# A change to a kernel

A Trainium2 kernel in raw Bass. Each change is traced through the code before it is run; then its result is given, and at the end why.

## The inputs

From the reference program:

~~~python
D_MODEL = 2048
BATCH = 1
SEQ = 256
DEPTH = 1
D_MIX = D_MODEL
D_POOL = D_MIX // 2
POOL_WINDOWS = (2, 4, 8, 16)
N_POOL_GROUPS = len(POOL_WINDOWS)
POOL_GROUP = D_POOL // N_POOL_GROUPS
D_ATTN = D_MIX - D_POOL
HEAD_DIM = 128
N_HEADS = D_ATTN // HEAD_DIM
IDX_HEADS = 16
IDX_DIM = 64
TOPK_MAX = 256
Q_BLOCK = 128
D_FF = 5632
CONV_WIDTH = 3
EPS = 1e-6
D_IN = D_POOL + 3 * D_ATTN + IDX_HEADS * IDX_DIM + IDX_DIM + IDX_HEADS
D_MIX_2 = D_MODEL
CONV_W = D_MIX_2 // 2
CONV_GROUPS = 16
GLA_HEADS = 4
GLA_DV = D_MIX_2 - CONV_W
HEAD_V = GLA_DV // GLA_HEADS
GLA_DK = GLA_DV // 2
HEAD_K = GLA_DK // GLA_HEADS
GATE_RANK = 16
GATE_TAU = 16
CHUNK = 64
CONV_K = 3
D_IN_2 = 3 * CONV_W + 2 * GLA_DK + 2 * GLA_DV + GATE_RANK
_drawn_inputs = setup_inputs
def setup_inputs(seed=0):
    out = dict(first_inputs(seed))
    for name, value in second_inputs(seed + 1).items():
        if name != "x":
            out[name + "_2"] = value
    return out
def setup_inputs(seed=0):
    import zlib
    import numpy as np
    out = dict(_drawn_inputs(seed))
    spreads = {}
    factors = {'pool_scale': 4.679,
     'q_norm_g': 8.0,
     'k_norm_g': 8.0,
     'ffn_norm_g': 4.056,
     'conv_b': 8.0,
     'b_mod_2': 4.57,
     'mix_pre_w_2': 13.27,
     'mix_post_w_2': 40.816,
     'gate_w2_2': 2.964,
     'gate_b_2': 200.0,
     'gla_norm_w_2': 200.0,
     'ffn_pre_w_2': 20.405,
     'ffn_post_w_2': 42.136}
    for name, (base, spread) in spreads.items():
        noise = np.random.default_rng([zlib.crc32(name.encode()), seed]).standard_normal(out[name].shape)
        drawn = base * np.exp(spread * noise) if base else spread * noise
        out[name] = jnp.asarray(drawn.astype(out[name].dtype))
    for name, factor in factors.items():
        out[name] = (out[name] * factor).astype(out[name].dtype)
    return out
~~~

## The kernel

This version passes the check below. Parts that the changes do not touch are left out, as marked.

~~~python
from contextlib import ExitStack
import numpy as np
import concourse.bass as bass
from concourse import mybir
F32 = mybir.dt.float32
F32R = mybir.dt.float32r
ALU = mybir.AluOpType
ACT = mybir.ActivationFunctionType
AX_X = mybir.AxisListType.X
P = 128
D = 2048
S = 256
# ... lines 13 to 19 left out
HD = 128
# ... lines 21 to 25 left out
GLA_DV = 256
# ... lines 27 to 31 left out
BLOCK = 512
KC = 4
CHUNK_EL = KC * BLOCK
HALF = CHUNK_EL // 2
RAW_SLOTS = 4
HL_SLOTS = 4
BLOCK_CHUNKS = KT // KC
# ... lines 39 to 46 left out
A_ATTN, A_FFN, A_PSC, A_MPRE, A_FPRE, A_MPOST, A_GB, A_QG, A_KG, A_GLA, A_CW = 0, 16, 32, 40, 56, 72, 88, 92, 93, 94, 96
# ... lines 48 to 119 left out
def two_blocks(nc, consts, x_in, out, w):
    with ExitStack() as ctx:
# ... lines 122 to 124 left out
        def sem(name):
            if name not in sems:
                sems[name] = ctx.enter_context(nc.semaphore(name))
            return sems[name]
        raw = sb("raw", [P, RAW_SLOTS, CHUNK_EL])
# ... lines 130 to 234 left out
        ATTEND = ((0, 0, 0, 4), (1, 0, 1, 5), (0, 1, 0, 5), (1, 1, 2, 6))
        raw_full = [sem(f"raw_full{s}") for s in range(RAW_SLOTS)]
# ... lines 237 to 255 left out
        def halved(name, i0):
            return i0 >= 0 and any(a <= i0 < b and layout == "S" for a, b, layout in RUNS[name])
        def halved_before(name, i0, blk):
            return 2 * sum(halved(n, i) for n in ("in1", "in2") if n <= name for i in range(6 if n < name else i0)) + blk
        HALVED_LOW = {"in1": 10240, "in2": 22016}
        def low_half_block(name, sub):
            return reg(HALVED_LOW[name] + BLOCK * sub, BLOCK).rearrange("p (f s) -> p f s", f=2)
        def run_pairs(eng, name, body):
            for a, b, layout in RUNS[name]:
                if b - a == 1:
                    body(a, a, 0, layout)
                else:
                    with eng.Fori(a, b) as i:
                        body(a, i, i - a, layout)
        def block_end(ph, i0, blk):
            return 2 * (ph.pairs[i0].m0 + 4 * (blk + 1))
        def blocks_before(name):
            return PH[name].pairs[0].b0
        REST = {"in1": rest1, "in2": rest2}
        BEFORE_DOWN = {"down1": PH["up1"].pairs[-1], "down2": PH["up2"].pairs[-1]}
        def down_end(name):
            return 2 * (PH[name].m0 + FT)
        block = ctx.enter_context(nc.Block())
        @block.sync
        def _(sp):
            def slot_free(n, r=0, stride=16):
                if n < RAW_SLOTS:
                    return
                kind, at = ORDER[n - RAW_SLOTS]
                if kind == "g":
                    sp.wait_ge(lo_ready, 2 * (at + 1) + r * stride)
                else:
                    sp.wait_ge(mod_step, at + 1 + r * UNIT_OPS)
# ... lines 289 to 309 stand in the diff
                sp.dma_start(raw[:, n % RAW_SLOTS, :], src).then_inc(raw_full[n % RAW_SLOTS], 16)
            def pairs(name, wt, column, step=0, beside=None):
                ph = PH[name]
                def body(i0, i, r, layout):
                    pair = ph.pairs[i0]
                    for n, kind, at in pair_items(pair):
                        if kind == "g":
                            blk, c = divmod(at - pair.m0, 4)
                            k0 = K_ORDER[name][c] * KC * P
                            src = wt[k0:k0 + KC * P, bass.ds(settled(column(i0, blk) + step * r), BLOCK)]
                            slot_free(n, r)
                            if layout == "S":
                                k0, n0 = c % 2 * 2 * KC * P, column(i0, blk) + S * (c // 2)
                                sp.dma_start(raw[:, n % RAW_SLOTS, :].rearrange("p (k n) -> p k n", k=2 * KC),
                                             wt[k0:k0 + 2 * KC * P, n0:n0 + S].rearrange("(k p) n -> p k n", p=P)).then_inc(
                                                 raw_full[n % RAW_SLOTS], 16)
                                continue
                            load_columns(n, src)
                            if beside and n in beside:
                                beside[n]()
                        else:
                            load_mod(n, at % 4, pair.unit, r)
                run_pairs(sp, name, body)
            def down(name, wt):
                ph = PH[name]
                def load(n, kt, r):
                    src = wt[bass.ds(settled(kt * P), P), :]
                    slot_free(n, r)
                    sp.dma_start(raw[:, n % RAW_SLOTS, :], src).then_inc(raw_full[n % RAW_SLOTS], 16)
                for j in range(4):
                    load(ph.n0 + j, j, 0)
                with sp.Fori(0, (FT - 4) // DOWN_BODY) as r:
# ... lines 342 to 346 left out
            def load_rest(name, wt, c0, cols):
                with nc.allow_non_contiguous_dma(reason="the last few columns of w_in"):
                    sp.dma_start(REST[name].rearrange("p (k n) -> p k n", k=KT),
                                 wt[:, c0:c0 + cols].rearrange("(k p) n -> p k n", p=P)).then_inc(sem(f"rest_{name}"), 16)
            def load_parameters():
# ... lines 352 to 365 left out
                for dst, src in loads:
                    sp.dma_start(dst, src).then_inc(sem("second_params"), 16)
                load_rest("in1", w["w_in"], IN1_REST, IDX_REST)
                sp.dma_start(c_row[:], w["c_2"].rearrange("(o d) -> o d", o=1).partition_broadcast(P)).then_inc(sem("c_loaded"), 16)
            def load_pool():
                sp.wait_ge(w_used, 2 * (PH["in1"].rest + 1))
                sp.dma_start(pool_w, w["pool_w"].rearrange("g (c p) d -> p g c d", p=P)).then_inc(sem("pool_w_loaded"), 16)
            loads = [(con[:, 0:C_LVL], consts[:, 0:C_LVL]),
                     (stage[A_ATTN:A_ATTN + KT, 0, :], w["attn_norm_g"].rearrange("(r p) -> r p", p=P))]
            assert len(loads) == N_FIRST
            for dst, src in loads:
                sp.dma_start(dst, src).then_inc(sem("first_params"), 16)
            pairs("in1", w["w_in"], lambda i, blk: IN1_STARTS[i] + BLOCK * blk, beside={RAW_SLOTS - 1: load_parameters, PH["in1"].pairs[2].n0 + 7: load_pool})
            pairs("out1", w["w_out"], lambda i, blk: 1024 * i + BLOCK * blk)
            pairs("up1", w["w_up"], lambda i, blk: BLOCK * i + F * blk, BLOCK)
            sp.wait_ge(sem("pv_done"), 4)
            sp.dma_start(gate_w2, w["gate_w2_2"]).then_inc(sem("gate_loaded"), 16)
            load_rest("in2", w["w_in_2"], IN2_REST, GATE_RANK)
            down("down1", w["w_down"])
            pairs("in2", w["w_in_2"], lambda i, blk: IN2_STARTS[i] + BLOCK * blk)
            pairs("out2", w["w_out_2"], lambda i, blk: 1024 * i + BLOCK * blk)
            pairs("up2", w["w_up_2"], lambda i, blk: BLOCK * i + F * blk, BLOCK)
            down("down2", w["w_down_2"])
            for t in range(TT):
                for n in range(4):
                    cols = slice(BLOCK * n, BLOCK * (n + 1))
                    sp.wait_ge(sem("x_out"), 4 * t + n + 1)
                    sp.dma_start(out[t * P:(t + 1) * P, cols], x[:, t, cols]).then_inc(sem("stored"), 16)
            sp.wait_ge(sem("stored"), 16 * 4 * TT)
        @block.scalar
        def _(act):
            seq = [0]
            def link(ins):
                seq[0] += 1
                ins.then_inc(sem("act_step"), 1)
# ... lines 401 to 409 stand in the diff
                nc.scalar.activation(w_hi[:, hh % HL_SLOTS, :], raw[:, n % RAW_SLOTS, half * HALF:(half + 1) * HALF], ACT.Copy).then_inc(hi_ready, 1)
            def rest_rounds(name, cols):
                act.wait_ge(sem(f"rest_{name}"), 16)
                n_el = KT * cols // 2
                for half in range(2):
                    hh = 2 * PH[name].rest + half
                    act.wait_ge(w_used, hh - HL_SLOTS + 1)
                    nc.scalar.activation(w_hi[:, hh % HL_SLOTS, 0:n_el], REST[name][:, half * n_el:(half + 1) * n_el],
                                         ACT.Copy).then_inc(hi_ready, 1)
            def lead(name, halves=range(4)):
                for h in halves:
                    round_half(PH[name].m0 + h // 2, h % 2)
            def pairs(name, epi, narrow=0, between=None):
                ph = PH[name]
                def body(i0, i, r, layout):
                    pair = ph.pairs[i0]
                    for c in range(8):
                        if i0 > 0 or c >= {"in1": 4, "in2": 3}.get(name, 2):
                            for half in range(2):
                                round_half(pair.m0 + c, half, r, raw_stride(pair))
                        if c == 1 and halved(name, i0 - 1):
                            low_out_halved(name, i0 - 1, 1, 1)
                        elif c == 1 and i0 > 0:
                            epi(ph, 1, i0 - 1, i - 1, r)
                        if layout == "S" and c in (3, 5, 7):
                            low_out_halved(name, i0, c // 7, c // 2 % 2 == 0)
                        elif c == 5:
                            epi(ph, 0, i0, i, r)
                        if between:
                            between(8 * i0 + c)
                    if narrow and i0 == 0:
                        rest_rounds(name, narrow)
                run_pairs(act, name, body)
            def low_out_halved(name, i0, blk, sub):
                sub = int(sub)
                pair, n = PH[name].pairs[i0], halved_before(name, i0, blk)
                act.wait_ge(w_used, 2 * (pair.m0 + 4 * blk + 2 * (sub + 1)))
                if n:
                    act.wait_ge(sem("halved_first"), n) if sub == 0 else act.wait_ge(epi_done, pair.b0 + blk)
                nc.scalar.activation(low_half_block(name, sub), main(sub).rearrange("p (f l s) -> p f l s", f=2, l=2)[:, :, 1, :],
                                     ACT.Copy).then_inc(sem("halved_low"), 1)
            def last_epi(name, epi):
                i = RUNS[name][-1][1] - 1
                low_out_halved(name, i, 1, 1) if halved(name, i) else epi(PH[name], 1, i, i, 0)
            flat = xt.rearrange("p k s -> p (k s)")
            def square(src, at, total):
                n = src.shape[-1]
                return nc.scalar.activation(flat[:, at:at + n], src, ACT.Square, accum_out=sm(total))
            def square_of_x(p, t, j, cols):
                square(x[:, t, cols], D * t + cols.start, N_SS + 8 * p + 4 * t + j).then_inc(sem(f"sq{p}{t}"), 1)
            def deviation(p, t):
                act.wait_ge(sem("ss_ready"), 2 * p + t + 1)
                nc.scalar.activation(sm(SD + 2 * p + t), sm(SS + 2 * p + t), ACT.Sqrt, bias=sm(EPS_AT), scale=1.0 / D).then_inc(sem("sd_ready"), 1)
            def post_deviation(n):
                act.wait_ge(sem("post_ss"), n + 1)
                nc.scalar.activation(sm(P_SD + n), sm(P_RSTD + n), ACT.Sqrt, bias=sm(EPS_AT), scale=1.0 / D).then_inc(sem("post_sd"), 1)
            def normed_part(p, c):
                act.wait_ge(sem("rstd_ready"), 2 * p + 2)
                cols = slice(BLOCK * c, BLOCK * (c + 1))
# ... lines 469 to 478 stand in the diff
                lead(name, (1,))
                for k in range(1, KT // 2):
                    act.wait_ge(sem("turned"), k + 1)
                    for kk in range(2):
                        kt = 2 * k + kk
                        nc.scalar.activation(xt[:, kt, :], turn_bank(0, k)[:, S * kk:S * (kk + 1)], ACT.Copy,
                                             scale=gain[:, kt:kt + 1]).then_inc(sem("xt_rest"), 1)
                    act.wait_ge(sem("xt_rest"), 2 * k)
                    nc.scalar.activation(a_raw[:, 2 * k:2 * k + 2, 0, :], xt[:, 2 * k:2 * k + 2, :], ACT.Copy).then_inc(act_hi, 1)
                    if k > 1:
                        lead(name, (k,))
            def scaled_hi(k):
                act.wait_ge(sem("xt_scaled"), k + 1)
                nc.scalar.activation(a_hi[:, 2 * k:2 * k + 2, :], xt[:, 2 * k:2 * k + 2, :], ACT.Copy).then_inc(act_hi, 1)
            def norm(p, name, scale, shift=None):
                def evict(k):
                    act.wait_ge(sem("turned"), 8 * p + k + 1)
                    for kk in range(2):
                        kt = 2 * k + kk
                        ins = nc.scalar.activation(xt[:, kt, :], turn_bank(p, k)[:, S * kk:S * (kk + 1)], ACT.Identity,
                                                   bias=shift[:, kt:kt + 1], scale=scale[:, kt:kt + 1])
                    ins.then_inc(sem("xt_act"), 1)
                    act.wait_ge(sem("xt_act"), 4 * (p - 2) + k // 2 + 1)
                normed_part(p, 1)
                for k in range(KT // 2):
                    if shift is None:
                        act.wait_ge(sem("turned"), 8 * p + k + 1)
                        for kk in range(2):
                            kt = 2 * k + kk
                            ins = nc.scalar.activation(a_hi[:, kt, :], turn_bank(p, k)[:, S * kk:S * (kk + 1)], ACT.Copy,
                                                       scale=scale[:, kt:kt + 1])
                    elif k == 0:
# ... lines 511 to 526 left out
            def split_mixed(src, kts):
                for k in kts:
                    at = 2 * (k % 4)
                    nc.scalar.activation(a_hi[:, 2 * k:2 * k + 2, :], src[:, at:at + 2, :], ACT.Copy).then_inc(act_hi, 1)
# ... lines 531 to 545 left out
            def last_tap(q, ph, blk, i0, i, r, tiles):
                layer = q + 1
                dst = (c_gate, c_val)[blk]
# ... lines 549 to 553 left out
                for f in tiles:
                    tap = col[:, last, bass.ds(4 * i + f + FT * blk, 1)]
                    bias = col[:, 3, bass.ds(4 * i + f + FT * blk, 1)] if layer == 1 else 0.0
                    nc.scalar.activation(dst[:, f, :], up_sum[blk][:, f, :], ACT.Identity, bias=bias,
# ... lines 558 to 634 left out
            def qk_out(n):
                dst, wcol = ((kT, colA(A_KG)), (qT, colA(A_QG)))[n // 4]
                b, t = divmod(n % 4, 2)
                act.wait_ge(sem("qk_turned"), n + 1)
                nc.scalar.activation(dst[:, 4 * b:4 * b + 4, t * P:(t + 1) * P], side(n % 4).rearrange("p (h s) -> p h s", h=4),
# ... lines 640 to 648 left out
            def attn_out(n):
                t, hg, b, _ = ATTEND[n]
# ... lines 651 to 719 left out
            def block_sums(at):
                if at in (7, 11, 15):
                    j = (at - 7) // 4
                    act.wait_ge(epi_done, blocks_before("out1") + j + 1)
                    for t in range(TT):
                        square_of_x(1, t, j, slice(BLOCK * j, BLOCK * (j + 1)))
# ... lines 726 to 729 left out
            square_of_x(1, 0, 3, slice(3 * BLOCK, D))
# ... lines 731 to 733 left out
            square_of_x(1, 1, 3, slice(3 * BLOCK, D))
# ... lines 735 to 739 left out
            for t in range(TT):
                for n in range(4):
                    act.wait_ge(sem("x2_new"), 4 * t + n + 1)
                    square_of_x(2, t, n, slice(BLOCK * n, BLOCK * (n + 1)))
# ... lines 744 to 819 left out
            for t in range(TT):
# ... lines 821 to 825 left out
                for n in range(4):
                    act.wait_ge(sem("x3_new"), 4 * t + n + 1)
                    square_of_x(3, t, n, slice(BLOCK * n, BLOCK * (n + 1)))
# ... lines 829 to 851 left out
        def _(dve):
# ... lines 853 to 858 left out
            def low_half(m, half, r=0):
                n, hh = RAW_OF[m], 2 * m + half
                dve.wait_ge(hi_ready, hh + 1 + r * 16)
                v.tensor_tensor(w_lo[:, hh % HL_SLOTS, :], raw[:, n % RAW_SLOTS, half * HALF:(half + 1) * HALF],
                                w_hi[:, hh % HL_SLOTS, :].bitcast(F32), ALU.subtract).then_inc(lo_ready, 1)
            def rest_lows(name, cols):
                n_el = KT * cols // 2
# ... lines 866 to 873 left out
            def mod_chunk(k, r):
                n, c = RAW_OF_MOD[k], k % 4
                dve.wait_ge(raw_full[n % RAW_SLOTS], 16 * (n // RAW_SLOTS + 1) + r * 48)
                rows = raw[:, n % RAW_SLOTS, :]
# ... lines 878 to 926 left out
            def normed(p, t, cols):
                v.tensor_scalar(hn[:, t, cols], x[:, t, cols], sm(RSTD + 2 * p + t), None, ALU.mult).then_inc(sem("hn_dve"), 1)
            HALVES = (slice(0, D // 2), slice(D // 2, D))
            def normed_block(p, c):
                normed(p, 1, slice(BLOCK * c, BLOCK * (c + 1)))
# ... lines 932 to 978 left out
            def split_mixed(name, src, kts, done):
                for n, k in enumerate(kts):
                    at = 2 * (k % 4)
                    dve.wait_ge(act_hi, 8 * FILL[name] + done + n + 1)
                    v.tensor_tensor(a_lo[:, 2 * k:2 * k + 2, :], src[:, at:at + 2, :], a_hi[:, 2 * k:2 * k + 2, :].bitcast(F32),
# ... lines 984 to 1002 left out
            def tap(q, ph, blk, i0, i, r, j):
                row = ((4, 5), (7, 8))[q][j]
                shift = 2 - j
                dst = (c_gate, c_val)[blk]
                n = q * 22 + 2 * i0 + blk
                dve.wait_ge(sem("conv_first" if j else "conv_second"), 4 * n + 4 + 8 * r)
                for f in range(4):
                    ins = v.scalar_tensor_tensor(
                        out=dst[:, f, shift:], in0=up_sum[blk][:, f, 0:S - shift], scalar=col[:, row, bass.ds(4 * i + f + FT * blk, 1)],
                        in1=dst[:, f, shift:], op0=ALU.mult, op1=ALU.add)
                    if j:
                        ins.then_inc(sem("conv_second"), 1)
                    elif f == 3:
# ... lines 1016 to 1042 left out
                            if h == 6 and due:
                                tap(q, *ended, 1)
                        if between:
                            between(8 * i0 + c)
                run_pairs(dve, name, body)
            def down(name, q, up_name):
                ph, up_ph = PH[name], PH[up_name]
                def split_g(j, kt, r):
                    dve.wait_ge(sem("g_hi"), FT * q + j + 1 + DOWN_BODY * r)
                    v.tensor_tensor(a_lo[:, j % 4, :], g[:, bass.ds(kt, 1), :].rearrange("p f s -> p (f s)"),
                                    a_hi[:, j % 4, :].bitcast(F32), ALU.subtract).then_inc(sem("g_split"), 1)
                for j in range(4):
                    split_g(j, j, 0)
                lead(name, range(3))
                up_add(q, up_ph, 1, 10, 10, 0)
                lead(name, range(3, 4))
                tap(q, up_ph, 0, 10, 10, 0, 0)
                for half in range(2):
                    low_half(ph.m0 + 2, half)
                tap(q, up_ph, 1, 10, 10, 0, 1)
                for half in range(2):
                    low_half(ph.m0 + 3, half)
                tap(q, up_ph, 1, 10, 10, 0, 0)
                gated(q, up_ph, 10, 10, 0)
                with dve.Fori(0, (FT - 4) // DOWN_BODY) as r:
                    for n, kind, at in down_items(ph):
                        if kind == "m":
                            mod_chunk(at, r)
                            continue
                        split_g(at - ph.m0, r * DOWN_BODY + (at - ph.m0), r)
                        for half in range(2):
                            low_half(at, half, r)
# ... lines 1075 to 1081 stand in the diff
                first = slice(0, BLOCK)
                dve.wait_ge(sem("turned"), 1)
                for kt in range(2):
                    v.tensor_scalar(xt[:, kt, :], turn_bank(0, 0)[:, S * kt:S * (kt + 1)], gain[:, kt:kt + 1], None,
                                    ALU.mult).then_inc(sem("xt_first"), 1)
                dve.wait_ge(sem("w_first"), 1)
                v.tensor_tensor(w_lo[:, 0, first], raw[:, 0, first], w_hi[:, 0, first].bitcast(F32), ALU.subtract)
                dve.wait_ge(sem("first_hi"), 1)
                v.tensor_tensor(a_raw[:, 0, 1, :], xt[:, 0, :], a_raw[:, 0, 0, :].bitcast(F32), ALU.subtract).then_inc(sem("first_ready"), 1)
                dve.wait_ge(hi_ready, 1)
                v.tensor_tensor(w_lo[:, 0, BLOCK:HALF], raw[:, 0, BLOCK:HALF], w_hi[:, 0, BLOCK:HALF].bitcast(F32),
                                ALU.subtract).then_inc(lo_ready, 1)
                dve.wait_ge(act_hi, 1)
                v.tensor_tensor(a_raw[:, 1, 1, :], xt[:, 1, :], a_raw[:, 1, 0, :].bitcast(F32), ALU.subtract).then_inc(act_ready, 1)
                lead(name, (1,))
                for k in range(1, KT // 2):
                    dve.wait_ge(act_hi, k + 1)
                    v.tensor_tensor(a_raw[:, 2 * k:2 * k + 2, 1, :], xt[:, 2 * k:2 * k + 2, :], a_raw[:, 2 * k:2 * k + 2, 0, :].bitcast(F32),
                                    ALU.subtract).then_inc(act_ready, 1)
                    if k > 1:
                        lead(name, (k,))
                    for n in ((), (), (0, 1), (2, 3), (4,), (5,), (6,), (7,))[k]:
                        square_of_x(n)
                for t in range(TT):
                    mean_square(0, t)
            def rstd_diagonal(t):
                reciprocal(0, t)
                v.tensor_scalar(rstd_diag[:, t, :], ident, sm(RSTD + t), None, ALU.mult).then_inc(sem("diag_ready"), 1)
            def scaled(k):
                dve.wait_ge(sem("rstd_out"), 1)
                v.tensor_tensor(xt[:, 2 * k:2 * k + 2, :], xt[:, 2 * k:2 * k + 2, :], rstd_row.unsqueeze(1).to_broadcast([P, 2, S]),
                                ALU.mult).then_inc(sem("xt_scaled"), 1)
# ... lines 1114 to 1175 left out
            def mixer1(at):
# ... lines 1177 to 1208 left out
                if at in (19, 26):
                    n = (at - 19) // 7
                    dve.wait_ge(sem("qk_sq"), n + 1)
                    src = (kT, qT)[n].rearrange("p h s -> p (h s)").rearrange("p (n d) -> p n d", d=HD)
                    ss = sm(QK_SS + 16 * n, 16)
                    link(v.tensor_reduce(ss, src, AX_X, ALU.add))
# ... lines 1215 to 1233 left out
            cols = slice(3 * BLOCK, D)
            dve.wait_ge(sem("out1_first"), 1)
            v.tensor_tensor(x[:, 0, cols], main(1)[:, 0:BLOCK], x[:, 0, cols], ALU.add).then_inc(sem("x1_new"), 1)
# ... lines 1237 to 1241 left out
            v.tensor_tensor(x[:, 1, cols], main(1)[:, BLOCK:2 * BLOCK], x[:, 1, cols], ALU.add).then_inc(epi_done, 1)
# ... lines 1243 to 1252 left out
            def add_down(t, n):
# ... lines 1254 to 1257 left out
                cols, at = slice(BLOCK * n, BLOCK * (n + 1)), D * t + BLOCK * n
                v.tensor_tensor(x[:, t, cols], ps[:, at:at + BLOCK], x[:, t, cols], ALU.add).then_inc(sem("x2_new"), 1)
# ... lines 1260 to 1412 left out
            def gated_out(t, j, blk):
                cols = slice(BLOCK * j, BLOCK * (j + 1))
                return v.tensor_tensor(y[:, t, cols], main(blk)[:, BLOCK * t:BLOCK * (t + 1)], g_row[:, cols], ALU.mult)
# ... lines 1416 to 1427 left out
            def add_gated(t, n, c):
                cols = slice(BLOCK * c, BLOCK * (c + 1))
                return v.scalar_tensor_tensor(out=x[:, t, cols], in0=y[:, t, cols], scalar=sm(P_RSTD + n), in1=x[:, t, cols],
# ... lines 1431 to 1460 left out
            for t in range(TT):
                for n in range(4):
# ... lines 1463 to 1465 left out
                    cols, at = slice(BLOCK * n, BLOCK * (n + 1)), D * t + BLOCK * n
                    v.tensor_tensor(y[:, t, cols], ps[:, at:at + BLOCK], g_row[:, cols], ALU.mult).then_inc(sem("y_gated"), 1)
# ... lines 1468 to 1472 left out
        def _(pool):
# ... lines 1474 to 1508 left out
        def _(pe):
            mmul = nc.tensor.matmul
            def three(dst, lhs_hi, lhs_lo, rhs_hi, rhs_lo, start, stop):
                mmul(dst, lhs_hi, rhs_hi, start=start, stop=False, skip_group_check=True)
                mmul(dst, lhs_hi, rhs_lo, start=False, stop=False, skip_group_check=True)
                return mmul(dst, lhs_lo, rhs_hi, start=False, stop=stop, skip_group_check=True)
            def rest(name, cols):
                a = a_raw if name == "in1" else a_hl
                for half in range(2):
                    hh = 2 * PH[name].rest + half
                    pe.wait_ge(lo_ready, hh + 1)
                    for kk in range(KT // 2):
                        kt = KT // 2 * half + kk
                        wc = slice(kk * cols, (kk + 1) * cols)
                        mm = three(side(0)[0:cols, 0:S], w_hi[:, hh % HL_SLOTS, wc], w_lo[:, hh % HL_SLOTS, wc], a[:, kt, 0, :],
                                   a[:, kt, 1, :], kt == 0, kt == KT - 1)
                    mm.then_inc(w_used, 1)
            def half_T(dst, hh, kts, first, last, tiles=range(TT), a=None):
                for kk, kt in enumerate(kts):
                    hi, lo = (a_hi[:, kt, :], a_lo[:, kt, :]) if a is None else (a[:, kk, 0, :], a[:, kk, 1, :])
                    for t in tiles:
                        tok = slice(t * P, (t + 1) * P)
                        wc = slice(kk * BLOCK, (kk + 1) * BLOCK)
                        mm = three(dst[:, t * BLOCK:(t + 1) * BLOCK], hi[:, tok], lo[:, tok],
# ... lines 1533 to 1535 left out
            def half_W(dst, hh, kts, first, last):
                a = a_hl if hh >= 16 else a_raw
                for kk, kt in enumerate(kts):
# ... lines 1539 to 1542 left out
                    for ft in range(4):
                        wc = slice(kk * BLOCK + ft * P, kk * BLOCK + (ft + 1) * P)
                        mm = three(dst[:, ft * S:(ft + 1) * S], w_hi[:, hh % HL_SLOTS, wc], w_lo[:, hh % HL_SLOTS, wc],
                                   a[:, kt, 0, :], a[:, kt, 1, :], first and kk == 0 and ft % 2 == 0, last and kk == len(kts) - 1)
                return mm
            def half_M(dst, hh, kts, first, last, r):
                def columns(kk, ft):
                    return slice(kk * BLOCK + ft * P, kk * BLOCK + (ft + 1) * P)
                def rounded():
                    for kk, kt in enumerate(kts):
                        for ft in range(4):
                            mm = mmul(dst[:, BLOCK * ft:BLOCK * (ft + 1)], w_hi[:, hh % HL_SLOTS, columns(kk, ft)],
# ... lines 1555 to 1557 left out
                def remaining():
                    pe.wait_ge(lo_ready, hh + 1 + 16 * r)
                    for kk, kt in enumerate(kts):
                        for ft in range(4):
                            mm = mmul(dst[:, BLOCK * ft + S:BLOCK * (ft + 1)], w_lo[:, hh % HL_SLOTS, columns(kk, ft)], a_hi[:, kt, :],
# ... lines 1563 to 1569 left out
            def half_S(dst, hh, kts, first, last):
                def columns(kk, ft):
                    return slice(kk * S + ft * P, kk * S + (ft + 1) * P)
                def rounded():
                    for kk, kt in enumerate(kts):
                        for ft in range(2):
                            mm = mmul(dst[:, BLOCK * ft:BLOCK * (ft + 1)], w_hi[:, hh % HL_SLOTS, columns(kk, ft)],
                                      a_hl[:, kt, :, :].rearrange("p l s -> p (l s)"), start=first and kk == 0,
                                      stop=last and kk == len(kts) - 1, skip_group_check=True)
                    return mm
                def remaining():
                    pe.wait_ge(lo_ready, hh + 1)
                    for kk, kt in enumerate(kts):
                        for ft in range(2):
                            mm = mmul(dst[:, BLOCK * ft + S:BLOCK * (ft + 1)], w_lo[:, hh % HL_SLOTS, columns(kk, ft)], a_hi[:, kt, :],
                                      start=False, stop=False, skip_group_check=True)
                    return mm
                if hh % 2 == 0:
                    rounded()
                    return remaining()
                remaining()
                return rounded()
            def by_tokens(name, pair):
                for t in range(TT):
                    for c in (2, 3):
                        for half in range(2):
                            hh = 2 * (pair.m0 + 4 + c) + half
                            if t == 0:
                                pe.wait_ge(lo_ready, hh + 1)
                            kts = [KC * K_ORDER[name][c] + 2 * half + kk for kk in range(2)]
                            mm = half_T(main(1), hh, kts, False, c == 3 and half == 1, (t,))
                            if t == 1:
# ... lines 1602 to 1608 stand in the diff
                def body(i0, i, r, layout):
                    pair = ph.pairs[i0]
                    for blk in range(2):
                        b = pair.b0 + blk
                        if layout == "M":
                            n = summed + 2 * i0 + blk
                            if i0 == 0:
                                pe.wait_ge(epi_done, pair.b0)
                            else:
                                pe.wait_ge(sem("up_summed"), n - 1 + 2 * r)
                        elif b >= 2:
                            pe.wait_ge(epi_done, b - 1 + 2 * r)
                        if layout == "T" and blk == 0 and (halved(name, i0 - 1) or i0 == 0 and name == "out2"):
                            pe.wait_ge(sem("halved_first"), halved_before("in2" if name == "out2" else name, 6 if name == "out2" else i0, 0))
                        if layout == "S" and halved_before(name, i0, blk):
                            pe.wait_ge(sem("halved_first"), halved_before(name, i0, blk))
                        tail = name in ("out1", "out2") and i0 == 1 and blk == 1
                        for c in range(2 if tail else BLOCK_CHUNKS):
                            for half in range(2):
                                hh = 2 * (pair.m0 + 4 * blk + c) + half
                                if hh:
                                    pe.wait_ge(hi_ready if layout in ("M", "S") and half == 0 else lo_ready, hh + 1 + 16 * r)
                                if hh and blk == 0 and (i0 == 0 or name == "in1" and i0 == 1):
                                    pe.wait_ge(act_ready, 8 * (f + i0) + 2 * c + half + 1)
                                kts = [KC * K_ORDER[name][c] + 2 * half + kk for kk in range(2)]
                                begin, end = c + half == 0, c == BLOCK_CHUNKS - 1 and half == 1
                                if layout == "S":
                                    if c == 2 and half == 0:
                                        pe.wait_ge(epi_done, b)
                                    kts = [2 * KC * (c % 2) + KC * half + kk for kk in range(KC)]
                                    mm = half_S(main(c // 2), hh, kts, c % 2 + half == 0, c % 2 + half == 2)
                                elif layout == "M":
                                    mm = half_M(quad(blk), hh, kts, begin, end, r)
                                elif name == "out2" and begin:
# ... lines 1643 to 1646 left out
                                if norm is not None and i0 == 0 and blk == 0 and c < 2:
                                    for k in LATE[norm][2 * c + half]:
                                        if norm == 0:
                                            turn_x(k)
# ... lines 1651 to 1660 left out
            def down(name, q):
                ph = PH[name]
                def half_down(j, half, r, tiles=range(TT)):
                    hh = 2 * (ph.m0 + j) + half
                    pe.wait_ge(lo_ready, hh + 1 + 16 * r)
                    for t in tiles:
                        for n in range(2):
                            at = t * D + half * HALF + n * BLOCK
                            tok = slice(t * P, (t + 1) * P)
                            wc = slice(n * BLOCK, (n + 1) * BLOCK)
# ... lines 1671 to 1686 left out
                for j in range(2, 4):
                    both(j, 0)
                with pe.Fori(0, (FT - 4) // DOWN_BODY - 1) as r:
                    for j in range(4, 4 + DOWN_BODY):
                        both(j, r)
                for j in range(FT - DOWN_BODY, FT - 2):
                    both(j, 0)
                last = range(FT - 2, FT)
                for t in range(TT):
                    tok = slice(t * P, (t + 1) * P)
                    for n in range(4):
                        bank = ps[:, t * D + n * BLOCK:t * D + (n + 1) * BLOCK]
                        wc = slice(n % 2 * BLOCK, (n % 2 + 1) * BLOCK)
                        for j in last:
                            slot = (2 * (ph.m0 + j) + n // 2) % HL_SLOTS
                            end = j == FT - 1
                            if t == 0 and n == 0:
                                pe.wait_ge(sem("g_split"), FT * q + j + 1)
                            if t == 0 and n % 2 == 0:
                                pe.wait_ge(lo_ready, 2 * (ph.m0 + j) + n // 2 + 1)
                            mm = mmul(bank, a_hi[:, j % 4, tok], w_hi[:, slot, wc], start=False, stop=False, skip_group_check=True)
                            if t == 1 and n in (1, 3) and end:
                                mm.then_inc(w_used, 1)
                            mm = mmul(bank, a_hi[:, j % 4, tok], w_lo[:, slot, wc], start=False, stop=False, skip_group_check=True)
                            if t == 1 and n == 3 and end:
                                mm.then_inc(w_used, 1)
                            mm = mmul(bank, a_lo[:, j % 4, tok], w_hi[:, slot, wc], start=False, stop=end, skip_group_check=True)
                        if t == 1 and n == 3:
                            mm.then_inc(w_used, 1)
                        else:
                            mm.then_inc(sem(f"{name}_bank"), 1)
            def keep_busy(n):
# ... lines 1719 to 1725 stand in the diff
                    for kk in range(2):
                        at = S * kk + P * t
                        mm = nc.tensor.transpose(turn_bank(0, k)[:, at:at + P], x[:, t, (2 * k + kk) * P:(2 * k + kk + 1) * P], ident)
                mm.then_inc(sem("turned"), 1)
            def turn(p, t, ks):
                for k in ks:
                    if t == 0:
                        pe.wait_ge(sem("hn_dve"), 4 * (p - 1) + (3 if p == 3 and k > 3 else k // 4 + 1))
                        if turned_there(p, k) >= 0:
                            pe.wait_ge(act_ready, 8 * (0, 3, 4, 6)[p] + turned_there(p, k) + 1)
                        if p == 2 and 2 <= k < 6:
                            pe.wait_ge(sem("x2_new"), 6 if k < 4 else 8)
                    elif k // 2 % 2:
                        pe.wait_ge(sem("hn_act"), 2 * (p - 1) + k // 4 + 1)
                    else:
                        pe.wait_ge(sem("hn_dve"), 4 * (p - 1) + (4 if k > 3 else 2 if p == 3 else 3))
                    for kk in range(2):
                        at = S * kk + P * t
                        mm = nc.tensor.transpose(turn_bank(p, k)[:, at:at + P], hn[:, t, (2 * k + kk) * P:(2 * k + kk + 1) * P], ident)
                    if t == 1:
# ... lines 1746 to 1758 stand in the diff
                    mm = mmul(side(3)[:, t * P:(t + 1) * P], ones, rstd_diag[:, t, :], start=True, stop=True, skip_group_check=True)
                mm.then_inc(sem("rstd_spread"), 1)
            def turn_columns():
                pe.wait_ge(sem("second_params"), 16 * N_SECOND)
                pe.wait_ge(act_ready, 8)
                for n in range(9):
                    at = SIDE + P * n
                    mm = nc.tensor.transpose(ps[:, at:at + rows[n]], stage[0:rows[n], n, :], ident[0:rows[n], 0:rows[n]])
                mm.then_inc(sem("cols_turned"), 1)
            def index_scores(n):
                t, b = divmod(n, 8)
                K = P * (t + 1)
                if n >= 4:
                    pe.wait_ge(sem("relu_ready"), n - 3)
                for j in range(2):
                    h = 4 * (b // 2) + b % 2 + 2 * j
                    half = slice(IDX_DIM * (h % 2), IDX_DIM * (h % 2 + 1))
                    mm = mmul(side(n % 4)[:, S * j:S * j + K], zw(0)[half, h // 2, t * P:(t + 1) * P], kidxT[half, 0:K],
                              start=True, stop=True, skip_group_check=True)
                mm.then_inc(sem("is_done"), 1)
            def qk_turn(n):
                b, t = divmod(n % 4, 2)
                pe.wait_ge(sem("qk_normed"), n // 4 + 1)
                pe.wait_ge(sem("relu_ready"), 16)
                if n >= 4:
                    pe.wait_ge(sem("qkT_ready"), n - 3)
                for h in range(4):
                    at = t * 512 + h * HD
                    mm = nc.tensor.transpose(side(n % 4)[:, h * P:(h + 1) * P], z[:, 2 + 2 * (n // 4) + b, at:at + HD], ident)
                mm.then_inc(sem("qk_turned"), 1)
            def scores(u):
                t, h0, nh, K = attention_unit(u)
# ... lines 1791 to 1872 left out
            keep_busy(2)
            turn(1, 1, range(4))
            keep_busy(3)
# ... lines 1876 to 1878 left out
            keep_busy(3)
            turn(2, 1, range(4))
            keep_busy(3)
            def vv(t, h):
                return z[:, 2 + h // 2, 512 * t + GLA_DV * (h % 2):512 * t + GLA_DV * (h % 2 + 1)]
            def level_scores(n):
# ... lines 1885 to 1892 left out
                for h in range(GLA_HEADS):
# ... lines 1894 to 1897 left out
                    for t in range(TT):
                        tok = slice(t * P, (t + 1) * P)
# ... lines 1900 to 1907 left out
            def mixer2(at):
# ... lines 1909 to 1919 left out
                if at == 37:
                    pe.wait_ge(sem("lvl_sum"), len(LEVELS))
                    sc = reg(A5, 1024).rearrange("p (h t i) -> p h t i", h=GLA_HEADS, t=TT)
                    for t in range(TT):
                        for h in range(GLA_HEADS):
                            dst = side(2 * t, 1024)[:, GLA_DV * h:GLA_DV * (h + 1)]
                            mm = mmul(dst, sc[:, h, t, :], vv(t, h), start=True, stop=t == 0, skip_group_check=True)
                            if t == 1:
                                mm = mmul(dst, cross[:, h, :], vv(0, h), start=False, stop=True, skip_group_check=True)
# ... lines 1929 to 1939 left out
            keep_busy(11)
            turn(3, 0, range(4))
            turn(3, 1, range(4))
            keep_busy(3)
# ... lines 1944 to 1948 left out
def kernel(**inputs):
# ... lines 1950 to 1957 left out
    x_in = dram("in_x", x.reshape(S, D))
# ... lines 1959 to 1968 left out
    two_blocks(nc, consts, x_in, out, w)
    r = run_bass_kernel_spmd(nc, [arrays], core_ids=[0])
    return r.results[0]["out_x"].reshape(x.shape)
~~~

## The check

Each version is built for the chip and then run in the instruction-level simulator with its race detector on. The run must end, and the outputs must be finite and agree with the reference within bounds. A version can fail by a data race, a semaphore race, a deadlock, NaN or inf, wrong values, a read of memory that it has not written, or a refusal by the build. The simulator fills memory that was never written with NaN and refuses most reads of bytes that still belong to an earlier tile.

## Change 1, to the kernel above

~~~diff
--- before.py
+++ after.py
@@ -289,21 +289,24 @@
             def settled(value):
                 return value if type(value) is int else sp.snap(value)
             def load_columns(n, src):
-                if n == 0:
-                    dst = raw[:, 0, :].rearrange("p (k n) -> p k n", k=KC)
+                if n < 2:
+                    dst = raw[:, n, :].rearrange("p (k n) -> p k n", k=KC)
                     src = src.rearrange("(k p) n -> p k n", p=P)
-                    load_x(0)
-                    sp.dma_start(dst[:, 0:2, :], src[:, 0:2, :]).then_inc(sem("first_half"), 16)
-                    load_x(1)
-                    sp.dma_start(dst[:, 2:4, :], src[:, 2:4, :]).then_inc(raw_full[0], 16)
+                    load_x(2 * n)
+                    for kk in ((0, 1), (1, 2)) if n == 0 else ((0, 2),):
+                        sp.dma_start(dst[:, slice(*kk), :], src[:, slice(*kk), :]).then_inc(sem(f"raw_part{n}{kk[0]}"), 16)
+                    load_x(2 * n + 1)
+                    sp.dma_start(dst[:, 2:4, :], src[:, 2:4, :]).then_inc(raw_full[n], 16)
+                    if n == 1:
+                        load_x(4)
                     return
                 sp.dma_start(raw[:, n % RAW_SLOTS, :].rearrange("p (k n) -> p k n", k=KC),
                              src.rearrange("(k p) n -> p k n", p=P)).then_inc(raw_full[n % RAW_SLOTS], 16)
-                if n in (1, 2):
-                    load_x(n + 1)
-            def load_x(j):
-                cols = slice(BLOCK * j, BLOCK * (j + 1))
-                sp.dma_start(x[:, :, cols], x_in.rearrange("(t p) d -> p t d", p=P)[:, :, cols]).then_inc(sem(f"x_loaded{j}"), 16)
+                if n == 2:
+                    load_x(5)
+            def load_x(i):
+                cols = slice(S * i, S * (i + 1)) if i < 4 else slice(BLOCK * (i - 2), BLOCK * (i - 1))
+                sp.dma_start(x[:, :, cols], x_in.rearrange("(t p) d -> p t d", p=P)[:, :, cols]).then_inc(sem(f"x_loaded{i}"), 16)
             def load_mod(n, c, unit, r):
                 src = w["w_mod_2"][bass.ds(settled(unit * BLOCK + c * P + r * BLOCK), P), :]
                 slot_free(n, r)
@@ -401,9 +404,9 @@
                 act.wait_ge(sem("act_step"), seq[0])
             def round_half(m, half, r=0, raw_add=0):
                 n, hh = RAW_OF[m], 2 * m + half
-                if hh == 0:
-                    act.wait_ge(sem("first_half"), 16)
-                elif half == 0 or hh == 1:
+                if hh == 2:
+                    act.wait_ge(sem("raw_part10"), 16)
+                elif half == 0 or hh in (1, 3):
                     act.wait_ge(raw_full[n % RAW_SLOTS], 16 * (n // RAW_SLOTS + 1) + r * raw_add)
                 if hh >= HL_SLOTS:
                     act.wait_ge(w_used, hh - HL_SLOTS + 1 + r * 16)
@@ -469,10 +472,11 @@
                 nc.scalar.activation(hn[:, 1, cols], x[:, 1, cols], ACT.Copy, scale=sm(RSTD + 2 * p + 1)).then_inc(sem("hn_act"), 1)
             def fill_first(name, gain):
                 first = slice(0, BLOCK)
-                act.wait_ge(sem("first_half"), 16)
+                act.wait_ge(sem("raw_part00"), 16)
                 nc.scalar.activation(w_hi[:, 0, first], raw[:, 0, first], ACT.Copy).then_inc(sem("w_first"), 1)
                 act.wait_ge(sem("xt_first"), 1)
                 nc.scalar.activation(a_raw[:, 0, 0, :], xt[:, 0, :], ACT.Copy).then_inc(sem("first_hi"), 1)
+                act.wait_ge(sem("raw_part01"), 16)
                 nc.scalar.activation(w_hi[:, 0, BLOCK:HALF], raw[:, 0, BLOCK:HALF], ACT.Copy).then_inc(hi_ready, 1)
                 act.wait_ge(sem("xt_first"), 2)
                 nc.scalar.activation(a_raw[:, 1, 0, :], xt[:, 1, :], ACT.Copy).then_inc(act_hi, 1)
@@ -1075,7 +1079,8 @@
             def square_of_x(n):
                 j, t = divmod(n, TT)
                 cols = slice(BLOCK * j, BLOCK * (j + 1))
-                dve.wait_ge(sem(f"x_loaded{j}"), 16)
+                for i in ((0, 1), (2, 3), (4,), (5,))[j]:
+                    dve.wait_ge(sem(f"x_loaded{i}"), 16)
                 v.scalar_tensor_tensor(out=reg(BLOCK * n, BLOCK), in0=x[:, t, cols], scalar=1.0, in1=x[:, t, cols], op0=ALU.mult,
                                        op1=ALU.mult, accum_out=sm(N_SS + 4 * t + j)).then_inc(sem(f"sq0{t}"), 1)
             def fill_first(name, gain):
@@ -1602,7 +1607,7 @@
                                 mm.then_inc(w_used, 1)
                     if t == 0:
                         mm.then_inc(sem(f"{name}_first"), 1)
-            LATE = (((), (4, 5), (), (6, 7)), ((4,), (5,), (6,), (7,))) + (((), (4, 5), (6,), (7,)),) * 2
+            LATE = (((2,), (3, 4), (), (5, 6, 7)), ((4,), (5,), (6,), (7,))) + (((), (4, 5), (6,), (7,)),) * 2
             def pairs(name, narrow=0, between=None, summed=None, norm=None):
                 ph = PH[name]
                 f = FILL[name]
@@ -1719,7 +1724,7 @@
                 for _ in range(n):
                     mmul(main(0)[:, 512:768], ident, con[:, 0:256], start=True, stop=True, skip_group_check=True)
             def turn_x(k):
-                pe.wait_ge(sem(f"x_loaded{k // 2}"), 16)
+                pe.wait_ge(sem(f"x_loaded{k if k < 4 else k // 2 + 2}"), 16)
                 if k >= 6:
                     pe.wait_ge(act_ready, k - 5)
                 for t in range(TT):
@@ -1746,13 +1751,14 @@
                         mm.then_inc(sem("turned"), 1)
             rows = [A_ROWS, B_ROWS] + [CONV_ROWS] * 7
             pe.wait_ge(sem("blank"), 1)
-            for _ in range(12):
+            for _ in range(3):
                 mmul(main(0)[:, 512:768], reg(0, P), reg(0, S), start=True, stop=True, skip_group_check=True)
             pe.wait_ge(sem("first_params"), 16 * N_FIRST)
             nc.tensor.transpose(main(0)[:, 0:KT], stage[0:KT, 0, :], ident[0:KT, 0:KT]).then_inc(sem("cols_turned"), 1)
-            for k in range(4):
-                turn_x(k)
             keep_busy(2)
+            turn_x(0)
+            keep_busy(2)
+            turn_x(1)
             def spread_rstd():
                 pe.wait_ge(sem("diag_ready"), TT)
                 for t in range(TT):
~~~

### Trace

**Step 1. The hunks in order.**
- H1 (sync): `load_columns` splits chunks n=0 and n=1. It uses `raw_part00`, `raw_part01`, `raw_part10`, `raw_full[0]` and `raw_full[1]`. `load_x` now has six pieces, `x_loaded0`..`x_loaded5`.
- H2 (scalar): `round_half` waits on `raw_part10` for hh=2, and on `raw_full` for hh 1 and 3.
- H3 (scalar): `fill_first` waits on `raw_part00`, then on `raw_part01`.
- H4 (vector): `square_of_x` waits on one or two `x_loaded` semaphores.
- H5 (tensor): `LATE[0]` becomes `((2,), (3, 4), (), (5, 6, 7))`.
- H6 (tensor): `turn_x` picks another `x_loaded` name.
- H7 (tensor): the warm-up goes from 12 matmuls to 3. Only turns 0 and 1 come before `pairs`, and each follows a `keep_busy(2)`, which writes `main(0)[:, 512:768]`.

**Step 2. Byte coverage of raw slots 0 and 1.** A slot is 4 × 512 elements and HALF is 1024.
- n=0: `dst[:, 0:1]` is elements 0:512 (`raw_part00`), `dst[:, 1:2]` is 512:1024 (`raw_part01`), and `dst[:, 2:4]` is 1024:2048 (`raw_full[0]`).
- n=1: `((0, 2),)` gives elements 0:1024 (`raw_part10`), and the rest goes to `raw_full[1]`.

The conditional in the `for` header selects between two tuples of pairs, so `slice(*kk)` is well formed. The f-string gives 00, 01 and 10, exactly the three names waited on. Each semaphore belongs to one DMA in flight and is waited on at 16. No element is left unloaded.

**Step 3. Does each reader of those bytes wait for the right part?**
- ACT reads `raw[:, 0, first]` after `raw_part00`, and `raw[:, 0, BLOCK:HALF]` after the new `raw_part01` wait.
- hh=1 (m=0, half 1) waits on `raw_full[0]` ≥ 16.
- hh=2 reads `raw[:, 1, 0:HALF]` after `raw_part10`.
- hh=3 reads the second half after `raw_full[1]` ≥ 16, which the list `(1, 3)` supplies.
- hh=4 has half==0 and waits on `raw_full[2]`. hh=5 is covered by that wait, since n=2 is still one DMA.

Could hh=0 reach `round_half` and wait only on `raw_full[0]`? The printed first-fill leads are `(1,)` and then `(k,)` for k>1, and `pairs` starts at c=4 for in1, pair 0. So hh=0 is made in `fill_first` alone.

DVE reads slot 0 after `w_first`, then after `hi_ready` 1. It reads slot 1 after `hi_ready` 3 and 4. Each of these follows ACT's own DMA wait.

**Step 4. Reuse of slots 0 and 1.** n=4 waits for `lo_ready` 2. That needs hi 1 and hi 2, so all three slot-0 parts have landed and been read. n=5 waits for `lo_ready` 4, after `raw_part10` and `raw_full[1]`. The next increment of `raw_full[1]` therefore comes from a DMA issued after the first value was consumed. `16 * (n // RAW_SLOTS + 1)` still counts one increment of 16 per chunk, so no early wait can be met by a mixture.

**Step 5. Pieces of x.**
- Loads: i=0..3 cover 0:256, 256:512, 512:768 and 768:1024. i=4 gives `BLOCK * 2` to `BLOCK * 3`, 1024:1536. i=5 gives 1536:2048.
- Issue: n=0 issues 0 and 1; n=1 issues 2, 3 and 4; n=2 issues 5. All six are issued once, with `slot_free` returning at once for n<4.
- `turn_x(k)` reads 256k to 256k+256. k=0..3 wait on `x_loaded{k}`. k=4,5 give 4//2+2=4. k=6,7 give 5. These match.
- `square_of_x`: j=0 waits on 0,1; j=1 on 2,3; j=2 on 4; j=3 on 5. These match.

Unprinted lines might name `x_loaded` too. Nothing printed does, and they are not guessed at.

**Step 6. Can the new order on PE close a cycle?** PE runs turn 0, turn 1, then hh=0.
- DVE after `turned` 1 makes `xt_first`. ACT makes `first_hi`, `hi_ready` 1 and `act_hi` 1. DVE makes `lo_ready` 1 and `act_ready` 1. None of this needs a later turn, so hh=0 runs, `w_used` reaches 1, and turn 2 follows.
- hh=1 needs `lo_ready` 2 and `act_ready` 2. ACT's `lead(name, (1,))` and k=1 need only `turned` 2, which turn 1 supplies. hh=1 runs, then turns 3 and 4.
- hh=2 needs `act_ready` 3 and `lo_ready` 3. ACT k=2 waits for `turned` 3 (turn 2), then rounds hh=2.
- hh=3 needs index 4. ACT k=3 waits for `turned` 4 (turn 3). Then turns 5, 6 and 7 run, and turns 6 and 7 wait for `act_ready` 1 and 2, already reached.
- c=2, half 0 needs `act_ready` 5. ACT k=4 uses `turned` 5 (turn 4), and its lead hh=4 needs `w_used` 1.
- k=5, 6, 7 use turns 5, 6, 7, and leads hh=5, 6, 7 need `w_used` 2, 3, 4, all incremented by hh ≤ 3.

DVE's squares wait only on DMAs already issued. The chain runs through.

**Step 7. Are `turned` values still tied to the right bank?** The order is 0, 1, 2, 3, 4, 5, 6, 7, one increment each. The Trainium skill's TensorE page states that matmuls complete in program order, so value k+1 means turn k.

**Step 8. PSUM banks.** Does moving turns 2 and 3 behind hh=0 hit the accumulation in `main(0)`? The body of `turn_bank` is not printed. Formerly hh=0 wrote `main(0)` after turns 2 and 3 while waiting only on early fills, so banks shared with it would have lost unread turns. Their banks are thus separate from the running sum. A transposed bank holds 512 columns, one full bank.

`keep_busy` writes columns 512:768 of `main(0)`. The gain columns sit at `main(0)[:, 0:KT]`, one bank lower, so a reader of the gains sees neither overwrite nor same-bank access. hh=0 starts its group afresh afterwards on the same engine. Turns 6 and 7 keep their `k - 5` reuse wait, which follows the evictions of banks 0 and 1.

**Step 9. Warm-up.** The loop reads `reg(0, P)` and `reg(0, S)` after `blank`. Fewer trips touch nothing new. DVE's later write of `reg(0, 512)` follows `turned` 1, which is behind the warm-up in PE order. `keep_busy` before turn 0 reads `ident` and `con`, after `first_params`.

**Step 10. Build.** Five semaphore names become nine, four more. The total cannot be formed from the printed lines, and growth is small. The new DMAs are three-dimensional with a contiguous last dim and fp32 on both sides, legal for the queue. `load_x` is defined before any call runs.

**Step 11. Weighing.** No fault was met. The riskiest new access is ACT's read of `raw[:, 1, 0:HALF]` for hh=2, closed by `act.wait_ge(sem("raw_part10"), 16)`. Next is the later turning, closed by the walk in Step 6. What remains is the unprinted body of `turn_bank` and any unseen use of the renamed semaphores. The forecast is a pass.

Verdict before the run: it passes the check (chance of passing: 91 in 100).

### Result

The version passed the check. It also gave the right result on a Trainium2 chip.

## Why change 1 passed

A near version failed with a semaphore race:

~~~text
SemaphoreRace: Activation (I-1124) waits for semaphore $113 half_loaded0 >= 16, which can be met by SP (I-55) (incremented it to 16) and also by SP (I-56) (incremented it to 32): on hardware the wait may pass after either.
~~~

From that version to this one:

~~~diff
--- before.py
+++ after.py
@@ -295,5 +295,5 @@
                     load_x(2 * n)
                     for kk in ((0, 1), (1, 2)) if n == 0 else ((0, 2),):
-                        sp.dma_start(dst[:, slice(*kk), :], src[:, slice(*kk), :]).then_inc(sem(f"half_loaded{n}"), 16)
+                        sp.dma_start(dst[:, slice(*kk), :], src[:, slice(*kk), :]).then_inc(sem(f"raw_part{n}{kk[0]}"), 16)
                     load_x(2 * n + 1)
                     sp.dma_start(dst[:, 2:4, :], src[:, 2:4, :]).then_inc(raw_full[n], 16)
@@ -406,5 +406,5 @@
                 n, hh = RAW_OF[m], 2 * m + half
                 if hh == 2:
-                    act.wait_ge(sem("half_loaded1"), 16)
+                    act.wait_ge(sem("raw_part10"), 16)
                 elif half == 0 or hh in (1, 3):
                     act.wait_ge(raw_full[n % RAW_SLOTS], 16 * (n // RAW_SLOTS + 1) + r * raw_add)
@@ -473,9 +473,9 @@
             def fill_first(name, gain):
                 first = slice(0, BLOCK)
-                act.wait_ge(sem("half_loaded0"), 16)
+                act.wait_ge(sem("raw_part00"), 16)
                 nc.scalar.activation(w_hi[:, 0, first], raw[:, 0, first], ACT.Copy).then_inc(sem("w_first"), 1)
                 act.wait_ge(sem("xt_first"), 1)
                 nc.scalar.activation(a_raw[:, 0, 0, :], xt[:, 0, :], ACT.Copy).then_inc(sem("first_hi"), 1)
-                act.wait_ge(sem("half_loaded0"), 32)
+                act.wait_ge(sem("raw_part01"), 16)
                 nc.scalar.activation(w_hi[:, 0, BLOCK:HALF], raw[:, 0, BLOCK:HALF], ACT.Copy).then_inc(hi_ready, 1)
                 act.wait_ge(sem("xt_first"), 2)
~~~

The easiest place to break is raw slot 0. SP issues `dst[:, 0:1, :]` and `dst[:, 1:2, :]` back to back, with no wait between them. ACT reads `raw[:, 0, first]` (elements 0 to 511) while the second DMA may still be in flight.

The right version names each part with `sem(f"raw_part{n}{kk[0]}")`. `raw_part00` at 16 can come only from the first DMA, and `raw_part01` at 16 only from the second. The latter is waited on just before `raw[:, 0, BLOCK:HALF]` is read. The third DMA, for the upper half, increments `raw_full[0]`.

The near version put both parts on `half_loaded0`. Its message says that the ACT wait for 16 can be met by SP I-55 or by SP I-56; these are the two slot 0 parts, the only DMAs that the printed lines count on `half_loaded0`. The wait for 32 would need both, but the wait for 16 does not say which part landed.

The deciding rule is in the message. The Trainium skill's DMA page supports it: engines finish independently, and two DMAs in flight on one semaphore can fill each other's count. By that page a stale read by the near version is possible on a chip, but it was not run. `raw_part10` replaced `half_loaded1`, which had one DMA, so that rename alone removed no race.

The trace in hindsight. Steps 2 and 3 decided it: they matched each DMA of slots 0 and 1 to its own semaphore and wait, the very point on which the near version failed. Step 2 gave "Each semaphore belongs to one DMA in flight" without saying what sharing would cause.

Step 8 inferred the separation of the transpose banks from `main(0)`, because the body of `turn_bank` is left out. Step 3 took first rounding from the printed leads, and Step 5 left open unseen uses of `x_loaded`. The simulator pass and the right result on the chip settle that none of these doubts broke this version in those runs.

To carry over. When a change splits one DMA into parts that are consumed separately, check that each wait's value can be reached by only one set of completions: parts in flight together on one semaphore do not tell a wait for 16 which part landed.
